# A change to a kernel

A Trainium2 kernel in raw Bass. Each change is traced through the code before it is run; then its result is given, and at the end why.

## The inputs

From the reference program:

~~~python
D_MODEL = 1024
BATCH = 1
SEQ = 256
DEPTH = 2
GRID_W = 64
CTX_LEN = 256
HEAD_DIM = 64
Q_BLOCK = 128
ROPE_THETA = 10000.0
EPS = 1e-6
M_INIT = -1e30
M_HEADS = 4
M_HEAD_DIM = 128
M_WIDTH = M_HEADS * M_HEAD_DIM
M_CHUNK = 128
CONV_K = 3
G_HEADS = 8
G_KV_HEADS = 2
W_HEADS = 8
W_KV_HEADS = 2
WINDOW = 128
N_HEADS = 8
NB_ROWS = 8
NB_COLS = 16
N_BRANCH = 4
BRANCH_WIDTH = 512
N_EXPERTS = 32
N_GROUPS = 4
EXPERTS_PER_GROUP = N_EXPERTS // N_GROUPS
TOP_K = 2
D_EXPERT = 512
MOE_BLOCK = 128
PROJ_WIDTHS = (M_WIDTH, M_WIDTH, M_WIDTH, M_WIDTH, 4 * M_HEADS,
               G_HEADS * HEAD_DIM, G_KV_HEADS * HEAD_DIM, G_KV_HEADS * HEAD_DIM,
               W_HEADS * HEAD_DIM, W_KV_HEADS * HEAD_DIM, W_KV_HEADS * HEAD_DIM,
               N_HEADS * HEAD_DIM, N_HEADS * HEAD_DIM, N_HEADS * HEAD_DIM,
               N_BRANCH * D_MODEL)
N_PROJ = sum(PROJ_WIDTHS)
kernel_name = 'hybrid_mlstm_gqa_swa_natten_moe_dit_block'
_drawn_inputs = setup_inputs
def setup_inputs(seed: int = 0) -> dict:
    key = jax.random.key(seed)
    ks = jax.random.split(key, 32)
    f32 = jnp.float32
    L, D = DEPTH, D_MODEL
    def nrm(k, shape, scale):
        return jax.random.normal(k, shape, f32) * scale
    gate_base = jnp.array([-1.0, 3.0], f32).reshape(1, 1, 2, 1)
    return {
        'x': nrm(ks[0], (BATCH, SEQ, D), 1.0),
        'c': nrm(ks[1], (BATCH, D), 1.0),
        'ctx': nrm(ks[2], (BATCH, CTX_LEN, D), 1.0),
        'c_ctx': nrm(ks[3], (D,), 1.0),
        'w_mod': nrm(ks[4], (L, D, 6 * D), 0.5 * D ** -0.5),
        'b_mod': nrm(ks[5], (L, 6 * D), 0.02),
        'norm1_g': 1.0 + nrm(ks[6], (L, D), 0.05),
        'norm2_g': 1.0 + nrm(ks[7], (L, D), 0.05),
        'w_in': nrm(ks[8], (L, D, N_PROJ), D ** -0.5),
        'm_conv_w': nrm(ks[9], (L, CONV_K, 2 * M_WIDTH), CONV_K ** -0.5),
        'm_conv_b': nrm(ks[10], (L, 2 * M_WIDTH), 0.02),
        'm_gate_b': gate_base + nrm(ks[11], (L, 2, 2, M_HEADS), 0.2),
        'm_norm_g': 1.0 + nrm(ks[12], (L, M_WIDTH), 0.05),
        'g_qnorm': 1.0 + nrm(ks[13], (L, HEAD_DIM), 0.05),
        'g_knorm': 1.0 + nrm(ks[14], (L, HEAD_DIM), 0.05),
        'w_sink': nrm(ks[15], (L, W_HEADS), 0.5),
        'n_rel_bias': nrm(ks[16], (L, N_HEADS, 2 * NB_ROWS - 1, 2 * NB_COLS - 1), 0.5),
        'w_branch': nrm(ks[17], (L, N_BRANCH, BRANCH_WIDTH, D), BRANCH_WIDTH ** -0.5),
        'w_out': nrm(ks[18], (L, D, D), D ** -0.5),
        'w_router': nrm(ks[19], (D, N_EXPERTS), D ** -0.5),
        'router_bias': nrm(ks[20], (N_EXPERTS,), 0.01),
        'e_gate': nrm(ks[21], (L, N_EXPERTS, D, D_EXPERT), D ** -0.5),
        'e_up': nrm(ks[22], (L, N_EXPERTS, D, D_EXPERT), D ** -0.5),
        'e_down': nrm(ks[23], (L, N_EXPERTS, D_EXPERT, D), D_EXPERT ** -0.5),
        'final_g': 1.0 + nrm(ks[24], (D,), 0.05),
    }
def setup_inputs(seed=0):
    import zlib
    import numpy as np
    out = dict(_drawn_inputs(seed))
    spreads = {}
    factors = {'m_conv_b': 12.215,
     'g_qnorm': 3.029,
     'g_knorm': 2.696,
     'w_sink': 30.399,
     'n_rel_bias': 3.141}
    for name, (base, spread) in spreads.items():
        noise = np.random.default_rng([zlib.crc32(name.encode()), seed]).standard_normal(out[name].shape)
        drawn = base * np.exp(spread * noise) if base else spread * noise
        out[name] = __import__('jax').numpy.asarray(drawn.astype(out[name].dtype))
    for name, factor in factors.items():
        out[name] = (out[name] * factor).astype(out[name].dtype)
    return out
~~~

## The kernel

This version passes the check below. Parts that the changes do not touch are left out, as marked.

~~~python
from contextlib import ExitStack
import numpy as np
import concourse.bass as bass
from concourse import mybir
F32 = mybir.dt.float32
I32 = mybir.dt.int32
U32 = mybir.dt.uint32
ALU = mybir.AluOpType
ACT = mybir.ActivationFunctionType
AX = mybir.AxisListType
P = 128
D = 1024
# ... lines 13 to 15 left out
L = 2
GRID_W = 64
HD = 64
MD = 128
MH = 4
KT_D = D // P
EXPERTS = 32
# ... lines 23 to 27 left out
RING = 6
N_SLOT = 3
SLOT = 4096
N_DENSE = 2
HALF = 64
# ... lines 33 to 37 left out
COL = {}
_at = 0
for _n, _w in WIDTHS:
    COL[_n] = _at
# ... lines 42 to 44 left out
TILED = (False, True)
# ... lines 46 to 88 left out
STAGES = "ADBC"
HOLD = {"A": 2}
PAIRS = 4
def q_tiles(l):
# ... lines 93 to 98 stand in the diff
    gate = [("gate" + b, ft) for ft in range(8)]
# ... lines 100 to 106 stand in the diff
    return (MH if b == "A" else PAIRS) * q_tiles(l)
def stage_steps(l, b):
    return n_items(l, b) + (2 + HOLD[b] if b == "A" else 1)
def due(l, b, i):
    steps, n = stage_steps(l, b), len(fill_groups(l, b))
    if b == "C":
        steps, i = steps - 1, i - 1
    return range(max(n * i // steps, 0), n * (i + 1) // steps)
def fill_step(l, b, group):
    k = fill_groups(l, b).index(group)
    return next(i for i in range(stage_steps(l, b)) if k in due(l, b, i))
# ... lines 118 to 121 left out
def plan_dense():
    order = []
    for l in range(L):
        qt = q_tiles(l)
        for name, count in (("mod_a", 4), ("ht", 8), ("mq", 4), ("mk", 4), ("mv", 4), ("mif", 4), ("mo", qt), ("cum", 4),
                            ("cb", 2)):
            order += [(l, name, i) for i in range(count)]
        for b in STAGES:
            n = n_items(l, b)
            after = {"D": "B", "B": "C"}.get(b)
            for i in range(stage_steps(l, b)):
                if b == "A" and i < n and spread_head(l, i) is not None:
# ... lines 134 to 139 stand in the diff
        order += [(l, "valC", i) for i in range(8)]
        outs = 2 if l < L - 1 else 1
        for name, t in (("out", 0), ("out", 1), ("out", 2), ("h2t", 0), ("out", 3), ("h2t", 1), ("h2t", 2), ("router", 0),
                        ("h2t", 3), ("router", 1), ("router", 2), ("router", 3)):
            count = {"out": outs, "h2t": 2, "router": 1}[name]
            order += [(l, name, count * t + i) for i in range(count)]
# ... lines 146 to 156 left out
def hybrid_moe_kernel(nc, ins, out):
    G = plan_dense()
    ITEMS = plan_items()
    ctx = ExitStack()
    with ctx:
        def sb(name, shape, dt=F32):
            return ctx.enter_context(nc.sbuf_tensor(name, shape, dt))
        def sem(name):
            return ctx.enter_context(nc.semaphore(name))
        ring = sb("ring", [P, RING, SLOT])
        X = sb("X", [P, 4, D])
        HT = sb("HT", [P, KT_D, TOK])
# ... lines 169 to 171 left out
        csil = sb("csil", [P, 2, KT_D])
# ... lines 173 to 188 left out
        ident, ones = const("ident"), const("ones")
# ... lines 190 to 192 left out
        def br(a, n):
            return scr[:, BR0 + a:BR0 + a + n]
# ... lines 195 to 212 left out
        WK = 8192
        CBS = br(WK, 2048).rearrange("p (b d n) -> p b d n", b=2, d=2)
        DW = scr[:, 0:2048].rearrange("p (b d n) -> p b d n", b=2, d=2)
        A_P = scr[:, 2048:3072].rearrange("p (b n) -> p b n", b=2)
        A_PT = scr[:, 3072:4096].rearrange("p (b n) -> p b n", b=2)
        A_TMP = DW[:, 0, 0, :]
        PB = br(WK, 1024).rearrange("p (b n) -> p b n", b=2)
        PTP = br(WK + 1024, 1024).rearrange("p (b n) -> p b n", b=2)
        EB = br(WK + 2048, 1536).rearrange("p (h n) -> p h n", h=4)
        TMP = br(6144, 512)
        MODA = br(0, 2048)
        G1 = br(5120, 1024)
# ... lines 225 to 232 stand in the diff
        YS = br(8192, 2048).rearrange("p (b n) -> p b n", b=2)
        XT = br(10240, 768)
        HT2 = br(11008, 256).rearrange("p (c n) -> p c n", c=2)
        SE = br(11264, 384)
# ... lines 237 to 239 left out
        OVA = HT[:, :, :].rearrange("p k n -> p (k n)")
        OVB = scr[:, 0:4096]
# ... lines 242 to 264 left out
        low = [ctx.enter_context(nc.psum_tensor(f"bank{i}", [P, 512], F32)) for i in range(4)]
        SP_ = ctx.enter_context(nc.psum_tensor("score_banks", [P, 2, 512], F32))
# ... lines 267 to 272 stand in the diff
                   for l in range(L)]
        c_loaded = sem("c_loaded")
# ... lines 275 to 277 left out
        w_full = [sem(f"w_full{i}") for i in range(RING)]
        dense_full = sem("dense_full")
# ... lines 280 to 282 left out
        pool_step = sem("pool_step")
        csil_ready = sem("csil_ready")
# ... lines 285 to 290 stand in the diff
        h2_sum_ready = sem("h2_sum_ready")
        h2_var_ready = sem("h2_var_ready")
# ... lines 293 to 312 left out
        o_ready = sem("o_ready")
# ... lines 314 to 330 left out
        h2_stored = sem("h2_stored")
# ... lines 332 to 342 left out
        g_full = sem("g_full")
        u_full = sem("u_full")
# ... lines 345 to 348 left out
        y_full = sem("y_full")
# ... lines 350 to 367 left out
        yg_full = [sem(f"yg_full{i}") for i in range(2)]
        yg_used = sem("yg_used")
# ... lines 370 to 398 stand in the diff
                    src = wb.rearrange("(k p) n -> p k n", p=P)
# ... lines 400 to 408 stand in the diff
            add_in("gq", qt)
# ... lines 410 to 432 stand in the diff
            return slot_view(slot, width)
        def expert_weights(eng, l, slot, i, width):
            eng.wait_ge(w_full[slot], 16 * first_use[l, slot] + 16 * i)
            return slot_view(slot, width)
        def stored_before(l):
            return 16 + sum((32 if TILED[m] else 16) * EXPERTS // 2 for m in range(l))
        def parity_count(a, par):
            return (a + 1 - par) // 2
        def wait_alone(eng, *waits):
            for s, v in waits:
                eng.wait_ge(s, v)
            eng.sem_inc(passed, 1)
# ... lines 445 to 451 left out
        def dense_wait(eng, g):
            eng.wait_ge(dense_full, g + 1)
            return ps[g % N_DENSE]
        block = ctx.enter_context(nc.Block())
        @block.sync
        def _(sp):
            sp.dma_start(craw[:, 0, :], ins["c"]).then_inc(c_loaded, 16)
# ... lines 459 to 476 stand in the diff
                    else:
                        src = ins[("e_gate", "e_up", "e_down")[c]][l, bass.ds(e, 1)]
                    src = src.rearrange("a (p k) n -> p (a k) n" if c < 2 else "a (k p) n -> p (a k) n", p=P)
                    sp.dma_start(slot_view(3 * par + c, 512 if c < 2 else D), src).then_inc(w_full[3 * par + c], 16)
# ... lines 481 to 493 stand in the diff
                    sp.dma_start(G1, ins["norm1_g"][l + 1].partition_broadcast(P)).then_inc(next_loaded, 16)
                else:
                    sp.dma_start(G1, ins["final_g"].partition_broadcast(P)).then_inc(next_loaded, 16)
                eb = l * EXPERTS
                if not TILED[l]:
                    with sp.Fori(1, EXPERTS // 2) as i:
                        for j in range(2):
                            sp.wait_ge(g_full, eb + 2 * i - 1 + j)
                            load_expert(0, 2 * i + j, j)
                            sp.wait_ge(u_full, eb + 2 * i - 1 + j)
                            load_expert(1, 2 * i + j, j)
                            sp.wait_ge(y_full, 2 * (eb + 2 * i - 1 + j))
                            load_expert(2, 2 * i + j, j)
                else:
                    def refill(e, par, down_too):
                        sp.wait_ge(g_full, eb + e + 1)
                        load_expert(0, e + 2, par)
                        sp.wait_ge(u_full, eb + e + 1)
                        load_expert(1, e + 2, par)
                        if down_too:
                            sp.wait_ge(y_full, 2 * (eb + e))
# ... lines 515 to 520 left out
                    sp.wait_ge(y_full, 2 * (eb + EXPERTS - 2))
# ... lines 522 to 524 left out
            sp.wait_ge(out_stored, 16)
        @block.gpsimd
        def _(pool):
# ... lines 528 to 531 left out
            def par(dst, src):
                pool.dma_start(dst, src).then_inc(par_loaded, 16)
                return 16
            pool.dma_start(MODA, ins["b_mod"][0, 0:2 * D].partition_broadcast(P)).then_inc(mod_loaded, 16)
            pool.dma_start(G1, ins["norm1_g"][0].partition_broadcast(P)).then_inc(mod_loaded, 16)
# ... lines 537 to 540 left out
            for l in range(L):
# ... lines 542 to 548 left out
                n_par += par(sink[:, l, :], ins["w_sink"][l].partition_broadcast(P))
            assert n_par == N_PAR
            pool.memset(zeros_i[:, :], 0).then_inc(slots_zero, 1)
            pool.wait_ge(slots_zero, 1)
            for l in range(L):
# ... lines 554 to 560 stand in the diff
                    pool.wait_ge(x_done, 4 * l)
                rel = ins["n_rel_bias"]
                for hh in range(2):
                    if hh:
                        pool.wait_ge(bias_used, l + 1)
                    for half in range(2):
                        for h in range(4):
                            off = ((l * 8 + hh * 4 + h) * REL_H + (4 + 1 - half)) * REL_W + NB_COLS - GRID_W
# ... lines 569 to 577 stand in the diff
                    pool.dma_start(h2_dram[l][t * PN:t * PN + PN, :], H2[0:PN, t, :]).then_inc(h2_stored, 16)
                pool.wait_ge(dest_ready, l + 1)
                pool.wait_ge(slots_cleared, 16 * sum(N_BLK))
# ... lines 581 to 586 left out
                pool.wait_ge(h2_stored, 64 * (l + 1))
# ... lines 588 to 651 left out
        def _(act):
# ... lines 653 to 661 left out
            for l in range(L):
                PN = rows(l)
# ... lines 664 to 870 left out
        def _(pe):
            emitted = [0]
            def dense(g, mms):
                assert g == emitted[0], (g, emitted)
                emitted[0] += 1
                if g >= N_DENSE:
                    pe.wait_ge(dense_free[g % N_DENSE], g // N_DENSE)
                bank = ps[g % N_DENSE]
                ins_ = mms(bank)
                ins_.then_inc(dense_full, 1)
            def project_features(l, name, w, tiles, cols):
                for j in tiles:
                    def mms(bank):
                        for k in range(KT_D):
                            m = pe.matmul(bank[:, 0:cols], w[:, k, j * P:j * P + P], HT[:, k, 0:cols],
                                          start=k == 0, stop=k == KT_D - 1)
                        return m
                    dense(G[l, name, j], mms)
            def project_tokens(l, name, w, tiles, width):
                for t in tiles:
                    def mms(bank):
                        for k in range(KT_D):
                            m = pe.matmul(bank[:, 0:width], HT[:, k, t * P:t * P + P], w[:, k, 0:width],
                                          start=k == 0, stop=k == KT_D - 1)
                        return m
                    dense(G[l, name, t], mms)
            n_ov = pe.alloc_register("pe_overflows")
            pe.reg_mov(n_ov, 0)
            for l in range(L):
# ... lines 900 to 909 stand in the diff
                        return m
                    dense(G[l, stage, j], mms)
                def transposes(g, srcs, pn=P):
                    def mms(bank):
                        for k, s in enumerate(srcs):
                            m = pe.transpose(bank[:, k * pn:k * pn + pn], s, ident[0:pn, 0:pn])
                        return m
# ... lines 917 to 935 left out
                for t in range(4):
                    def mms(bank):
                        for d, order in enumerate(((2, 3, 0, 1), (3, 2, 1, 0))):
                            upto = order[:order.index(t) + 1]
                            for s in upto:
                                tri = ones if s != t else (const("from_here"), const("up_to_here"))[d]
                                m = pe.matmul(bank[:, 4 * d:4 * d + 4], tri, lf[:, s, 4 * d:4 * d + 4],
                                              start=s == upto[0], stop=s == t)
                        return m
# ... lines 945 to 947 left out
                        def mms(bank):
                            for s in range(4):
                                m = pe.matmul(bank[:, s * P:s * P + P],
                                              cc[:, s, 4 * d + h:4 * d + h + 1].to_broadcast([P, P]), ident,
                                              start=True, stop=True)
                            return m
# ... lines 954 to 958 left out
                def operands_transposed(b):
                    pe.wait_ge(rot_ready, 2 * l + "BC".index(b) + 1)
# ... lines 961 to 963 left out
                def gate(b, ft):
                    w = weights(pe, (l, "gate" + b, ft // 4))
                    def mms(bank):
                        for k in range(KT_D):
                            m = pe.matmul(bank[:, 0:NQ], w[:, k, (ft % 4) * P:(ft % 4) * P + P], HT[:, k, 0:NQ],
                                          start=k == 0, stop=k == KT_D - 1)
                        return m
                    dense(G[l, "gate" + b, ft], mms)
                def value(b, ft):
                    if ft == 0 and b == "A":
                        evacuated(G[l, "otA", qt - 1])
                    elif ft == 0:
                        pe.wait_ge(o_ready, 4 * l + STAGES.index(b) + 1)
                    wb = weights(pe, (l, "val" + b))
                    def mms(bank):
                        for k in range(4):
                            m = pe.matmul(bank[:, 0:NQ], wb[:, k, ft * P:ft * P + P], OT[b][:, k, 0:NQ],
                                          start=k == 0, stop=k == 3)
                        return m
                    dense(G[l, "val" + b, ft], mms)
                def fill(b, groups):
                    for k in groups:
                        name, j = fill_groups(l, b)[k]
                        if name[:4] == "gate":
# ... lines 988 to 995 stand in the diff
                            project_tokens(l, name, weights(pe, (l, name)), (j,), 512)
                        elif name in ("gq", "wq"):
                            project_tokens(l, name, weights(pe, (l, name)), (j,), 512)
                        elif name in ("gkv", "wkv"):
                            project_tokens(l, name, weights(pe, (l, name[0] + "k")), (j,), 256)
                def pairs(b):
                    c0, todo = ITEMS[l, b]
# ... lines 1003 to 1024 left out
                    def values(i):
# ... lines 1026 to 1031 left out
                        for n_, s in enumerate(tiles):
                            for hf in range(2):
                                at = j * P + hf * HD if b == "D" else P + hf * HD
# ... lines 1035 to 1038 left out
                    for i in range(n + 1):
                        if i:
                            turn(i - 1)
                        if i < n:
# ... lines 1043 to 1048 stand in the diff
                        if i:
                            values(i - 1)
                        fill(b, groups[half:])
                def attention():
                    a0, todo = ITEMS[l, "A"]
# ... lines 1054 to 1064 left out
                    def turn(i):
# ... lines 1066 to 1070 left out
                        src = A_P[:, a % 2, :]
# ... lines 1072 to 1116 left out
                            def mms(bank):
                                for k in range(KT_D):
                                    m = pe.matmul(bank[:, :], MG[:, k, t * P:t * P + P], wo[n][:, k, :], start=k == 0, stop=k == KT_D - 1)
                                return m
                            dense(G[l, "out", 2 * t + n], mms)
                    else:
                        def mms(bank):
                            for k in range(KT_D):
                                for n in range(2):
                                    m = pe.matmul(bank[n * HALF:n * HALF + HALF, :], MG[:, k, t * HALF:t * HALF + HALF], wo[n][:, k, :],
                                                  start=k == 0, stop=k == KT_D - 1)
                            return m
# ... lines 1129 to 1136 left out
                    def mms(bank):
                        for k in range(KT_D):
                            m = pe.matmul(bank[0:PN, 0:EXPERTS], HT[:, k, t * PN:t * PN + PN], w_router[:, k, :],
                                          start=k == 0, stop=k == KT_D - 1)
                        return m
# ... lines 1142 to 1156 left out
                    def mms(bank):
                        for s in range(t + 1):
                            tri = ones if s < t else const("before")
                            m = pe.matmul(bank[0:PN, 0:EXPERTS], tri[0:PN, 0:PN], M[:, s, :], start=s == 0, stop=s == t)
                        return m
# ... lines 1162 to 1263 left out
                with pe.If(most > cap):
                    with pe.Fori(1, N_BLK[l]) as b:
                        with pe.Fori(0, EXPERTS) as e:
                            have = pe.value_load(cnt_i[0:1, l, bass.ds(e, 1)], min_val=0, max_val=TOK)
                            with pe.If(have > b * cap):
# ... lines 1269 to 1283 left out
                                else:
                                    pe.sem_inc(ov_ht, 1)
# ... lines 1286 to 1290 left out
        def _(dve):
# ... lines 1292 to 1294 left out
            def free(g, ins_):
                ins_.then_inc(dense_free[g % N_DENSE], 1)
# ... lines 1297 to 1302 stand in the diff
                    dst = CS[stage][:, :, s * HALF:s * HALF + HALF]
                    last = dve.tensor_copy(dst, csil[:, s, :].unsqueeze(2).to_broadcast([P, KT_D, HALF]))
                last.then_inc(cs_ready, 1)
            def add_output(l, t):
                PN = rows(l)
# ... lines 1308 to 1311 left out
                dve.tensor_tensor(y0, y0, GA2[0:PN, :], ALU.mult).then_inc(yg_used, 1)
# ... lines 1313 to 1315 left out
            for l in range(L):
                PN = rows(l)
                qt = q_tiles(l)
                NQ = qt * P
                def modulated(dst, pn, t, scale, shift, done):
                    step(dve.scalar_tensor_tensor(out=dst[0:pn, t, :], in0=X[0:pn, t, :], scalar=rstd[0:pn, t:t + 1],
                                                  in1=scale[0:pn, :], op0=ALU.mult, op1=ALU.mult))
                    dve.tensor_tensor(dst[0:pn, t, :], dst[0:pn, t, :], shift[0:pn, :], ALU.add).then_inc(done, 1)
                def mod_a(n):
                    g = G[l, "mod_a", n]
                    bank = dense_wait(dve, g)
                    if n == 0:
                        if l:
                            dve.wait_ge(next_loaded, 32 * l)
                        else:
                            dve.wait_ge(mod_loaded, 32)
# ... lines 1332 to 1452 left out
                for t in range(qt):
                    for h in range(MH):
                        o_ = O[:, t, h * MD:(h + 1) * MD]
                        last = dve.scalar_tensor_tensor(out=o_, in0=o_, scalar=hrs[:, 4 * t + h:4 * t + h + 1],
# ... lines 1457 to 1460 left out
                dve.sem_inc(o_ready, 1)
# ... lines 1462 to 1467 left out
                def value(b, ft):
                    i = STAGES.index(b)
                    n = 32 * l + 8 * i + ft
                    g, gate = G[l, "val" + b, ft], G[l, "gate" + b, ft]
                    bank = dense_wait(dve, g)
                    dve.wait_ge(dense_free[gate % N_DENSE], gate // N_DENSE + 1)
                    if i == 0:
                        free_step(g, dve.scalar_tensor_tensor(out=SG[:, ft, 0:NQ], in0=SG[:, ft, 0:NQ], scalar=1.0,
                                                              in1=bank[:, 0:NQ], op0=ALU.add, op1=ALU.mult))
                        dve.tensor_copy(mixed(MG[:, ft, :]), natural(SG[:, ft, :])).then_inc(mg_done, 1)
                    else:
                        free_step(g, dve.scalar_tensor_tensor(out=SG[:, ft, 0:NQ], in0=SG[:, ft, 0:NQ], scalar=1.0,
# ... lines 1480 to 1499 stand in the diff
                    cb, sb_ = (a_.unsqueeze(1).to_broadcast([P, nh, 32]) for a_ in (c, s))
                    w = nh * 32
# ... lines 1502 to 1519 left out
                parts = qt + 4
                var_at = fill_step(l, "D", ("gkv", 3)) + 1
                rate = -(-parts // (n_items(l, "D") - var_at - 2))
                def prepare_normed(i):
                    RT = SET["B"]["RT"]
                    sq = RT[:, :, :].rearrange("p a n -> p (a n)")
                    for p in range(parts):
                        x, nh, t, gi, key = raw_part("B", p)
# ... lines 1528 to 1561 left out
                def attention(b):
                    c0, todo = ITEMS[l, b]
                    n = len(todo)
                    def peaks(i):
# ... lines 1566 to 1590 left out
                        if b == "C":
                            step(dve.scalar_tensor_tensor(out=nms[:, cols], in0=nm[:, cols], scalar=0.125,
                                                          in1=nsink[:, l, j:j + 5:4], op0=ALU.mult, op1=ALU.min))
                            last = dve.tensor_tensor(esink[:, cols], nms[:, cols], sink[:, l, j:j + 5:4], ALU.add)
                        else:
                            last = dve.tensor_scalar(nms[:, cols], nm[:, cols], 0.125, None, ALU.mult)
                        last.then_inc(pair_peak, 1)
                    def normalise(i):
# ... lines 1599 to 1606 left out
                        for hf in range(2):
                            last = dve.tensor_scalar(PB[:, hf, 0:w], PB[:, hf, 0:w], rden[:, hf:hf + 1], None, ALU.mult)
                        last.then_inc(pair_p, 1)
# ... lines 1610 to 1614 left out
                    for i in range(n + 1):
                        if i < n:
                            peaks(i)
                        if b == "D":
                            prepare_normed(i)
                        if b == "B":
# ... lines 1621 to 1626 stand in the diff
                        if i:
                            outputs(i - 1)
                        if i == n:
# ... lines 1630 to 1643 stand in the diff
                        bank = dense_wait(dve, g)
                        cols = slice(n * 512, n * 512 + 512)
                        src = bank[0:PN, :] if l < L - 1 else bank[n * HALF:n * HALF + HALF, :]
                        last = dve.scalar_tensor_tensor(out=TMP[0:PN, :], in0=src, scalar=0.5,
# ... lines 1648 to 1653 left out
                    dve.sem_inc(x_mid, 1)
# ... lines 1655 to 1671 left out
                SCO, SEL, SELM, OH = r4(0, 32), r4(128, 32), r4(256, 32), (r4(384, 32), r4(512, 32))
# ... lines 1673 to 1855 left out
~~~

## The check

Each version is built for the chip and then run in the instruction-level simulator with its race detector on. The run must end, and the outputs must be finite and agree with the reference within bounds. A version can fail by a data race, a semaphore race, a deadlock, NaN or inf, wrong values, a read of memory that it has not written, or a refusal by the build. The simulator fills memory that was never written with NaN and refuses most reads of bytes that still belong to an earlier tile. The race detector takes semaphore waits and drains, with what follows from them, as order. Queue order serves between TensorE's matmuls and transposes, except in the row-tile case below; on another engine it does not order a compute instruction's write after an earlier compute instruction's read, whatever the distance. It also counts as data races, when nothing orders them, two engines on one PSUM bank and 32-partition quadrant, reads included; two matmuls from different row tiles of one tiling mode into one bank and quadrant; and two Pool instructions in which different Q7 cores both read or both write the same 16 partitions, the cores being counted from each operand's start partition. A wait on an engine's compute instruction covers its earlier compute instructions. Most reads of SBUF or PSUM bytes last written under another tensor's name are refused, padding included.

## Change 1, to the kernel above

~~~diff
--- before.py
+++ after.py
@@ -93,6 +93,30 @@
     return 4 if l < L - 1 else 2
 def rows(l):
     return P if l < L - 1 else HALF
+def sum_blocks(l, b):
+    if b not in "BC":
+        return []
+    todo = [(l, n) for n in range(4, 12)]
+    half = len(todo) // 2
+    return todo[:half] if b == "B" else todo[half:]
+def sum_index(l, b, j):
+    return sum(len(sum_blocks(m, c)) for m in range(l + 1) for c in STAGES
+               if m < l or STAGES.index(c) < STAGES.index(b)) + j
+def sum_span(l, b, j):
+    steps, n = stage_steps(l, b) - 1, len(sum_blocks(l, b))
+    return j * steps // n, (j + 1) * steps // n
+def sum_list(l, b, j):
+    m, n = sum_blocks(l, b)[j]
+    return [(k, part) for k in range(KT_D if m < L - 1 else KT_D // 2) for part in range(2)]
+def ops_before(l, b, j):
+    return sum(len(sum_list(*key)) for key in sum_order()[:sum_index(l, b, j)])
+def sum_order():
+    return [(l, b, j) for l in range(L) for b in "BC" for j in range(len(sum_blocks(l, b)))]
+def prev_sum(at):
+    l, b, j = sum_order()[at - 1]
+    return l, "sum" + b, j
+def sums_at(l, b, i):
+    return [j for j in range(len(sum_blocks(l, b))) if sum_span(l, b, j)[1] == i]
 def fill_groups(l, b):
     qt = q_tiles(l)
     value = [("val" + STAGES[STAGES.index(b) - 1], ft) for ft in range(8)]
@@ -100,7 +124,7 @@
     if b == "A":
         return [(n, j) for n in ("nq", "nk", "nv") for j in range(4)] + gate
     if b == "C":
-        return value + gate + [("mod_b", n) for n in range(8)]
+        return value + gate
     q, kv = ("gq", "gkv") if b == "D" else ("wq", "wkv")
     return [(q, t) for t in range(qt)] + [(kv, t) for t in range(4)] + value + gate
 def n_items(l, b):
@@ -134,6 +158,7 @@
                     order += [(l, "cb", 2 * spread_head(l, i) + d) for d in range(2)]
                 if after and i == n:
                     order += [(l, "qt" + after, t) for t in range(qt)] + [(l, "kt" + after, 0)]
+                order += [(l, "sum" + b, j) for j in sums_at(l, b, i)]
                 order += [(l,) + fill_groups(l, b)[k] for k in due(l, b, i)]
             if b == "A":
                 order += [(l, "otA", t) for t in range(qt)]
@@ -225,8 +250,9 @@
         MODB = br(0, 3072)
         G2 = br(3072, 1024)
         GA2 = br(4096, 1024)
-        CS = {"mod_a": br(2048, 1024).rearrange("p (k m) -> p k m", k=KT_D),
-              "mod_b": br(5120, 1024).rearrange("p (k m) -> p k m", k=KT_D)}
+        CS = {"mod_a": br(2048, 1024).rearrange("p (k m) -> p k m", k=KT_D)}
+        ACC = br(WK + 2048, 1024).rearrange("p (s n) -> p s n", s=2)
+        ROW = br(WK + 3072, 512)
         RTR = br(0, 2400)
         HID = br(3328, 768).rearrange("p (b n) -> p b n", b=2)
         XE = br(6144, 2048).rearrange("p (b n) -> p b n", b=2)
@@ -267,6 +293,7 @@
         PT_ = ctx.enter_context(nc.psum_tensor("turned_banks", [P, 2, 512], F32))
         ps = low + [SP_[:, i, :] for i in range(2)] + [PT_[:, i, :] for i in range(2)]
         h2_dram = [nc.dram_tensor(f"h2_{l}", [4 * rows(l), D], F32, kind="Internal").ap() for l in range(L)]
+        mod_dram = [nc.dram_tensor(f"mod_{l}", [2, 6 * D], F32, kind="Internal").ap() for l in range(L)]
         slot_dram = [nc.dram_tensor(f"slot_{l}", [N_BLK[l] * CAP[l] * EXPERTS, 1], I32, kind="Internal").ap()
                      for l in range(L)]
         ys_dram = [nc.dram_tensor(f"ys_{l}", [N_BLK[l] * CAP[l] * EXPERTS, D], F32, kind="Internal").ap()
@@ -285,6 +312,12 @@
         cs_ready = sem("cs_ready")
         mod_loaded = sem("mod_loaded")
         next_loaded = sem("next_loaded")
+        acc_step = sem("acc_step")
+        half_full = [sem(f"half_full{i}") for i in range(2)]
+        acc_ready = sem("acc_ready")
+        row_loaded = sem("row_loaded")
+        row_ready = sem("row_ready")
+        row_stored = sem("row_stored")
         ss_ready = sem("ss_ready")
         var_ready = sem("var_ready")
         std_ready = sem("std_ready")
@@ -370,29 +403,48 @@
         x_done = sem("x_done")
         fin_ready = sem("fin_ready")
         out_stored = sem("out_stored")
+        def slot_view(slot, width):
+            k = SLOT // 512 if width <= 512 else SLOT // width
+            return ring[:, slot, 0:k * width].rearrange("p (k n) -> p k n", k=k)
+        def half_view(hf):
+            return ring[:, N_SLOT - 1, hf * (SLOT // 2):(hf + 1) * (SLOT // 2)].rearrange("p (k n) -> p k n", k=4)
         blocks = []
         BLOCK = {}
+        HALF_BLOCK = {}
         used = [0] * RING
+        half_used = [0, 0]
         first_use = {}
-        def add_block(key, src, width, done):
-            slot = sum(1 for k in BLOCK if k[0] == key[0]) % N_SLOT
-            parts = src if isinstance(src, list) else [(slice(0, P), src)]
-            used[slot] += len(parts)
-            BLOCK[key] = (slot, 16 * used[slot], width)
-            blocks.append((slot, parts, width, done))
+        last_users = {}
         def kview(ap, a, b):
             return ap.rearrange("(k p) n -> p k n", p=P)[:, :, a:b]
         for l in range(L):
             qt = q_tiles(l)
-            def upto(stage, n, l=l):
-                return (dense_full, G[l, stage, n - 1] + 1)
+            expert = EXPERTS * l - 1
+            user = [(-2, (s, v) if l else None) for s, v in ((g_full, expert), (u_full, expert), (y_full, 2 * expert))]
+            todo = []
+            def when(name, j):
+                for b in STAGES:
+                    if (name, j) in fill_groups(l, b):
+                        return 100 * STAGES.index(b) + fill_step(l, b, (name, j))
+                return 1000 if name in ("valC", "out") else -1
+            def add_block(key, src, width, stage, n, slot=None, l=l):
+                if slot is None:
+                    slot = sum(1 for k in BLOCK if k[0] == l) % (2 if key[1] in LATE else N_SLOT)
+                parts = src if isinstance(src, list) else [(slice(0, P), src)]
+                used[slot] += len(parts)
+                BLOCK[key] = (slot, 16 * used[slot], width)
+                free_at, wait = user[slot]
+                for rows_, part in parts:
+                    todo.append((free_at, len(todo), slot_view(slot, width)[rows_], part, wait, w_full[slot]))
+                user[slot] = (when(stage, n - 1), (dense_full, G[l, stage, n - 1] + 1))
+            LATE = ("wq", "wk", "valD", "gateB", "valB", "gateC", "valC", "out")
             w_in, w_mod = ins["w_in"][l], ins["w_mod"][l]
             def add_in(name, n, width=512, stage=None):
-                add_block((l, name), kview(w_in, COL[name], COL[name] + width), width, upto(stage or name, n))
+                add_block((l, name), kview(w_in, COL[name], COL[name] + width), width, stage or name, n)
             def add_gates(b):
                 for n in range(2):
                     a = COL["gate"] + BRANCHES.index(b) * D + n * 512
-                    add_block((l, "gate" + b, n), kview(w_in, a, a + 512), 512, upto("gate" + b, 4 * n + 4))
+                    add_block((l, "gate" + b, n), kview(w_in, a, a + 512), 512, "gate" + b, 4 * n + 4)
             def add_value(b):
                 wb = ins["w_branch"][l, BRANCHES.index(b)]
                 if b in "AD":
@@ -400,9 +452,9 @@
                 else:
                     src = [(slice(s_ * HALF, s_ * HALF + HALF), wb[s_ * 256:s_ * 256 + 256, :].rearrange("(j c) n -> c j n", j=4))
                            for s_ in range(2)]
-                add_block((l, "val" + b), src, D, upto("val" + b, 8))
+                add_block((l, "val" + b), src, D, "val" + b, 8)
             for n in range(4):
-                add_block((l, "mod", n), kview(w_mod, n * 512, n * 512 + 512), 512, upto("mod_a", n + 1))
+                add_block((l, "mod", n), kview(w_mod, n * 512, n * 512 + 512), 512, "mod_a", n + 1)
             for name, n in (("mq", 4), ("mk", 4), ("mv", 4), ("mo", qt), ("nq", 4), ("nk", 4), ("nv", 4)):
                 add_in(name, n)
             add_gates("A")
@@ -410,23 +462,35 @@
             add_in("gk", 4, 256, "gkv")
             add_value("A")
             add_gates("D")
+            half_user = [user[N_SLOT - 1]] * 2
+            for b in "BC":
+                for j in range(len(sum_blocks(l, b))):
+                    m, n = sum_blocks(l, b)[j]
+                    first, last = sum_span(l, b, j)
+                    for hf in range(2):
+                        half_used[hf] += 1
+                        HALF_BLOCK[l, b, j, hf] = 16 * half_used[hf]
+                        src = ins["w_mod"][m][hf * 512:hf * 512 + 512, n * 512:n * 512 + 512].rearrange("(k p) n -> p k n", p=P)
+                        free_at, wait = half_user[hf]
+                        todo.append((free_at, len(todo), half_view(hf), src, wait, half_full[hf]))
+                        half_user[hf] = (100 * STAGES.index(b) + first + (last - first) * (hf + 1) / 2,
+                                         (acc_step, ops_before(l, b, j) + len(sum_list(l, b, j)) * (hf + 1) // 2))
+            user[N_SLOT - 1] = half_user[1]
             add_in("wq", qt)
             add_in("wk", 4, 256, "wkv")
             add_value("D")
             add_gates("B")
             add_value("B")
             add_gates("C")
-            for n in range(4, 12):
-                add_block((l, "mod", n), kview(w_mod, n * 512, n * 512 + 512), 512, upto("mod_b", n - 3))
             add_value("C")
             for n in range(2):
-                add_block((l, "out", n), kview(ins["w_out"][l], n * 512, n * 512 + 512), 512, upto("out", 7 + n if l < L - 1 else 4))
+                slot = (1 - BLOCK[l, "valC"][0], N_SLOT - 1)[n]
+                add_block((l, "out", n), kview(ins["w_out"][l], n * 512, n * 512 + 512), 512, "out", 7 + n if l < L - 1 else 4, slot)
+            blocks.append([b[2:] for b in sorted(todo, key=lambda b: b[:2])])
+            last_users[l] = sorted([(user[slot][1], slot) for slot in range(N_SLOT)], key=lambda u: u[0][1])
             for slot in range(RING):
                 first_use[l, slot] = used[slot] + 1
                 used[slot] += EXPERTS // 2
-        def slot_view(slot, width):
-            k = SLOT // 512 if width <= 512 else SLOT // width
-            return ring[:, slot, 0:k * width].rearrange("p (k n) -> p k n", k=k)
         def weights(eng, key):
             slot, count, width = BLOCK[key]
             eng.wait_ge(w_full[slot], count)
@@ -459,18 +523,11 @@
             sp.dma_start(craw[:, 1, :], ins["c_ctx"]).then_inc(c_loaded, 16)
             sp.dma_start(X[0:HALF, :, :], ins["x"][0].rearrange("(t p) d -> p t d", p=HALF)).then_inc(x_loaded, 16)
             sp.dma_start(X[HALF:P, :, :], ins["ctx"][0].rearrange("(t p) d -> p t d", p=HALF)).then_inc(x_loaded, 16)
-            n_blocks = len(blocks) // L
             for l in range(L):
-                for n in range(l * n_blocks, (l + 1) * n_blocks):
-                    slot, parts, width, _done = blocks[n]
-                    if n >= l * n_blocks + N_SLOT:
-                        s, v = blocks[n - N_SLOT][3]
-                        sp.wait_ge(s, v)
-                    elif l:
-                        s, v = ((g_full, EXPERTS * l - 1), (u_full, EXPERTS * l - 1), (y_full, 2 * (EXPERTS * l - 1)))[slot]
-                        sp.wait_ge(s, v)
-                    for rows_, src in parts:
-                        sp.dma_start(slot_view(slot, width)[rows_], src).then_inc(w_full[slot], 16)
+                for dst, src, wait, arrived in blocks[l]:
+                    if wait:
+                        sp.wait_ge(*wait)
+                    sp.dma_start(dst, src).then_inc(arrived, 16)
                 def load_expert(c, e, par):
                     if isinstance(e, int):
                         src = ins[("e_gate", "e_up", "e_down")[c]][l, e:e + 1]
@@ -481,13 +538,9 @@
                 sp.wait_ge(mg_done, 32 * (l + 1))
                 for c in (1, 2):
                     load_expert(c, 1, 1)
-                last3 = sorted(blocks[(l + 1) * n_blocks - N_SLOT:(l + 1) * n_blocks], key=lambda b_: b_[3][1])
-                for slot, _src, _width, (s, v) in last3:
+                for (s, v), slot in last_users[l]:
                     sp.wait_ge(s, v)
                     load_expert(slot, 0, 0)
-                sp.wait_ge(dense_full, G[l, "h2t", 7] + 1)
-                sp.wait_ge(h2_stored, 64 * (l + 1))
-                load_expert(0, 1, 1)
                 sp.wait_ge(dest_ready, l + 1)
                 if l + 1 < L:
                     sp.dma_start(MODA, ins["b_mod"][l + 1, 0:2 * D].partition_broadcast(P)).then_inc(next_loaded, 16)
@@ -554,7 +607,6 @@
                 table = slot_dram[l].rearrange("(b r e) o -> r b (e o)", r=CAP[l], e=EXPERTS)
                 for b in range(N_BLK[l]):
                     pool.dma_start(table[:, b, :], zeros_i[0:CAP[l], :]).then_inc(slots_cleared, 16)
-            gathered = [0, 0]
             for l in range(L):
                 PN = rows(l)
                 if l:
@@ -569,9 +621,26 @@
                             src = bass.AP(rel.tensor, rel.offset + off, [[1, GRID_W], [REL_W, 6], [1, GRID_W]])
                             dst = EB[half * HALF:half * HALF + HALF, h, :].rearrange("p (r c) -> p r c", r=6)
                             pool.dma_start(dst, src).then_inc(bias_loaded, 16)
-                pool.wait_ge(o_ready, 4 * l + 3)
-                pool.dma_start(MODB, ins["b_mod"][l, 2 * D:5 * D].partition_broadcast(P)).then_inc(mod_loaded, 16)
-                pool.dma_start(GA2, ins["b_mod"][l, 5 * D:6 * D].partition_broadcast(P)).then_inc(mod_loaded, 16)
+                def load_row(b, j):
+                    m, n = sum_blocks(l, b)[j]
+                    pool.dma_start(ROW, ins["b_mod"][m, n * 512:n * 512 + 512].partition_broadcast(P)).then_inc(row_loaded, 16)
+                def store_row(b, j):
+                    m, n = sum_blocks(l, b)[j]
+                    at = sum_index(l, b, j)
+                    pool.wait_ge(row_ready, at + 1)
+                    for s_ in range(2):
+                        pool.dma_start(mod_dram[m][s_:s_ + 1, n * 512:n * 512 + 512],
+                                       ROW[s_ * HALF:s_ * HALF + 1, :]).then_inc(row_stored, 16)
+                    pool.wait_ge(row_stored, 32 * (at + 1))
+                pool.wait_ge(o_ready, 4 * l + 2)
+                for b in "BC":
+                    for j in range(len(sum_blocks(l, b))):
+                        load_row(b, j)
+                        store_row(b, j)
+                for s_ in range(2 if l < L - 1 else 1):
+                    rows_ = slice(s_ * HALF, s_ * HALF + HALF)
+                    pool.dma_start(MODB[rows_, :], mod_dram[l][s_, 2 * D:5 * D].partition_broadcast(HALF)).then_inc(mod_loaded, 16)
+                    pool.dma_start(GA2[rows_, :], mod_dram[l][s_, 5 * D:6 * D].partition_broadcast(HALF)).then_inc(mod_loaded, 16)
                 pool.dma_start(G2, ins["norm2_g"][l].partition_broadcast(P)).then_inc(mod_loaded, 16)
                 for t in range(4):
                     pool.wait_ge(h2_ready, 4 * l + t + 1)
@@ -900,10 +969,20 @@
                 PN = rows(l)
                 qt = q_tiles(l)
                 NQ = qt * P
+                def modulation_sum(b, j):
+                    pe.wait_ge(acc_ready, sum_index(l, b, j) + 1)
+                    both = l < L - 1
+                    def mms(bank):
+                        for s in range(2):
+                            at = s * HALF if both else 0
+                            m = pe.matmul(bank[at:at + HALF, :], ones[:, 0:HALF], ACC[:, s, :],
+                                          start=both or s == 0, stop=both or s == 1)
+                        return m
+                    dense(G[l, "sum" + b, j], mms)
                 def modulation(stage, j):
                     cs = CS[stage]
-                    pe.wait_ge(cs_ready, 2 * l + (1 if stage == "mod_a" else 2))
-                    w = weights(pe, (l, "mod", j + (4 if stage == "mod_b" else 0)))
+                    pe.wait_ge(cs_ready, l + 1)
+                    w = weights(pe, (l, "mod", j))
                     def mms(bank):
                         for k in range(KT_D):
                             m = pe.matmul(bank[:, :], cs[:, k, :], w[:, k, :], start=k == 0, stop=k == KT_D - 1)
@@ -988,8 +1067,6 @@
                             gate(b, j)
                         elif name[:3] == "val":
                             value(name[3], j)
-                        elif name == "mod_b":
-                            modulation("mod_b", j)
                         elif name in ("nq", "nk"):
                             project_features(l, name, weights(pe, (l, name)), (j,), NQ if name == "nq" else TOK)
                         elif name == "nv":
@@ -1043,6 +1120,8 @@
                             scores(i)
                         if i == n and b in "DB":
                             operands_transposed("B" if b == "D" else "C")
+                        for j in sums_at(l, b, i):
+                            modulation_sum(b, j)
                         groups = due(l, b, i)
                         half = (len(groups) + 1) // 2
                         fill(b, groups[:half])
@@ -1297,6 +1376,7 @@
             def free_step(g, ins_):
                 ins_.then_inc(dense_free[g % N_DENSE], 1)
                 dve.wait_ge(dense_free[g % N_DENSE], g // N_DENSE + 1)
+            sum_ops = [0]
             dve.wait_ge(csil_ready, 1)
             def spread_c(stage):
                 for s in range(2):
@@ -1480,20 +1560,45 @@
                                                               in1=bank[:, 0:NQ], op0=ALU.add, op1=ALU.mult))
                         dve.tensor_tensor(mixed(MG[:, ft, :]), mixed(MG[:, ft, :]), natural(SG[:, ft, :]), ALU.add).then_inc(mg_done, 1)
                         dve.wait_ge(mg_done, n + 1)
-                def mod_b(n):
-                    g = G[l, "mod_b", n]
-                    bank = dense_wait(dve, g)
-                    if n == 0:
-                        dve.wait_ge(mod_loaded, 32 + 48 * (l + 1))
-                    dst = MODB[:, n * 512:n * 512 + 512] if n < 6 else GA2[:, (n - 6) * 512:(n - 6) * 512 + 512]
-                    free_step(g, dve.tensor_tensor(dst, dst, bank[:, :], ALU.add))
+                def accumulate(b, j, ops):
+                    at = sum_index(l, b, j)
+                    both = l < L - 1
+                    for k, part in ops:
+                        if k == 0 and part == 0 and at:
+                            g = G[prev_sum(at)]
+                            dve.wait_ge(dense_full, g + 1)
+                        if sum_ops[0] >= 2:
+                            dve.wait_ge(acc_step, sum_ops[0] - 1)
+                        acc = ACC[:, part, :]
+                        c = csil[:, part if both else 0, (k if both else 2 * k + part):(k if both else 2 * k + part) + 1]
+                        row = k if both else 2 * k + part
+                        hf = row // 4
+                        dve.wait_ge(half_full[hf], HALF_BLOCK[l, b, j, hf])
+                        x = half_view(hf)[:, row % 4, :]
+                        if k == 0:
+                            m = dve.tensor_scalar(acc, x, c, None, ALU.mult)
+                        else:
+                            m = dve.scalar_tensor_tensor(out=acc, in0=x, scalar=c, in1=acc, op0=ALU.mult, op1=ALU.add)
+                        m.then_inc(acc_step, 1)
+                        sum_ops[0] += 1
+                    if ops[-1] == sum_list(l, b, j)[-1]:
+                        dve.wait_ge(acc_step, sum_ops[0])
+                        dve.sem_inc(acc_ready, 1)
+                def sum_rows(b, i):
+                    for j in sums_at(l, b, i):
+                        at = sum_index(l, b, j)
+                        both = l < L - 1
+                        pn = P if both else HALF
+                        g = G[l, "sum" + b, j]
+                        bank = dense_wait(dve, g)
+                        dve.wait_ge(row_loaded, 16 * (at + 1))
+                        free_step(g, dve.tensor_tensor(ROW[0:pn, :], ROW[0:pn, :], bank[0:pn, :], ALU.add))
+                        dve.sem_inc(row_ready, 1)
                 def fill(b, groups):
                     for k in groups:
                         name, j = fill_groups(l, b)[k]
                         if name[:3] == "val":
                             value(name[3], j)
-                        elif name == "mod_b":
-                            mod_b(j)
                 def rope(x, c, s, nh, RT):
                     xv = x.rearrange("p (h i two) -> p h i two", h=nh, two=2)
                     x0, x1 = xv[:, :, :, 0], xv[:, :, :, 1]
@@ -1621,6 +1726,7 @@
                             prepare_plain(i)
                         if i < n:
                             normalise(i)
+                        sum_rows(b, i)
                         groups = due(l, b, i)
                         half = (len(groups) + 1) // 2
                         fill(b, groups[:half])
@@ -1630,14 +1736,21 @@
                             dve.wait_ge(pair_done, c0 + n)
                             dve.sem_inc(o_ready, 1)
                         fill(b, groups[half:])
+                        for j in range(len(sum_blocks(l, b))):
+                            first, last = sum_span(l, b, j)
+                            ops, width = sum_list(l, b, j), last - first
+                            part = ops[len(ops) * (i - first) // width:len(ops) * (i - first + 1) // width] if first <= i < last else []
+                            if part:
+                                accumulate(b, j, part)
                 attention("D")
                 attention("B")
-                spread_c("mod_b")
                 attention("C")
                 for ft in range(8):
                     value("C", ft)
+                dve.wait_ge(mod_loaded, 32 + 80 * l + (80 if l < L - 1 else 48))
                 GA1, SH2, SC2 = (MODB[:, k * D:(k + 1) * D] for k in range(3))
-                step(dve.scalar_tensor_tensor(out=SC2, in0=SC2, scalar=1.0, in1=G2, op0=ALU.add, op1=ALU.mult))
+                step(dve.scalar_tensor_tensor(out=SC2[0:PN, :], in0=SC2[0:PN, :], scalar=1.0, in1=G2[0:PN, :],
+                                              op0=ALU.add, op1=ALU.mult))
                 def residual(t):
                     for n in range(2):
                         g = G[l, "out", 2 * t + n] if l < L - 1 else G[l, "out", t]
~~~

### Trace

1. The hunks, in the diff's order.
   - `sum_blocks`, `sum_index`, `sum_span` and related helpers are new. `mod_b` leaves `fill_groups`, and the plan gains `sumB` and `sumC`.
   - `CS["mod_b"]` goes. `ACC` (scr, br 10240..11264) and `ROW` (11264..11776) arrive.
   - `mod_dram` and the semaphores `acc_step`, `half_full[2]`, `acc_ready`, `row_loaded`, `row_ready`, `row_stored` are new.
   - Block planning becomes a sorted `todo`, with late blocks on ring slots 0 and 1 and modulation halves in slot 2.
   - The SP loop issues `blocks[l]`. The hand-over to experts uses `last_users`, and three lines after it are deleted.
   - Pool drops `gathered`, loads and stores `ROW`, then fills MODB, GA2 and G2.
   - PE gains `modulation_sum`. `cs_ready` becomes `l + 1`.
   - DVE gains `accumulate` and `sum_rows`, loses `mod_b`, and waits on `mod_loaded` once.

2. Spans. In layer 0 `n_items` is 16 for B and C, so the spans are (0,4), (4,8), (8,12), (12,16) and the sums fall at i = 4, 8, 12, 16. In layer 1 n is 8, with sums at 2, 4, 6, 8. Both loops run to i = n. PE emits transposes, then sums, then fills, which is the plan's order. The assert on `emitted` holds.

3. Does `accumulate` read `ACC` before the previous write lands? Op s waits for `acc_step` >= s-1, so ops 0..s-2 are complete, and op s-2 has the same part. The Trainium skill's VectorE page says a same-engine read after write needs a semaphore, and this wait is one. In layer 0, iteration 0 does ops 0..3 and iteration 3 does ops 12..15, after which comes a wait for all 16 and the `acc_ready` increment. The next block's first op waits for `dense_full` of the previous sum, so PE has read `ACC`.

4. Arithmetic. In layer 0 part 0 uses `csil[:,0,k]` and part 1 `csil[:,1,k]`, with rows k = 0..7 and half k//4. PE writes bank rows 0:64 and 64:128, each with start and stop set, in separate quadrants. In layer 1 row = 2k+part covers 0..7, and both matmuls accumulate into 0:64 with start only on the first. That matches the old sum over k.

5. Half refills. Half 0 of the next block waits for 8 of 16 ops, which is after iteration 1, and rows 0..3 are exactly ops 0..7. Half 1 waits for all 16. In layer 1 the counts are 4 and 8. Each `half_full` has one DMA outstanding, because its successor waits on ops that themselves waited for it. No mix of increments arises.

6. Can the sorted SP queue block itself? A half with free time f waits on DVE work of iterations before f. Regular blocks needed by then have smaller free times. For layer 0 the B halves after the first two sit at 202, 204, 206 and so on, and a block freed at step 205 goes between them. No cycle appears in B or C.

7. `ROW` traffic. Pool waits for `o_ready` 4l+2, after D, so `EB` (10240..11776) has lost its readers. It loads (`row_loaded` +16), DVE adds and completes through `free_step`, `row_ready` rises, and two one-row stores follow. Then `row_stored` >= 32(at+1) gates both the next load and the later DRAM reads. Other users of these columns in lines 195 to 212 are not printed.

8. `mod_loaded`. Layer 0 reaches 32 + 32 + 32 + 16 = 112, and the wait is 32 + 0 + 80 = 112. Layer 1 adds 48, and the wait is 32 + 80 + 48 = 160. Only rows 0:64 of MODB are refilled in layer 1, and the printed SC2 update is limited to PN = 64. The counts agree.

9. Slots at the end of a layer. `valC` takes one of slots 0 and 1, `out` 0 takes the other, and `out` 1 takes slot 2 after the last `acc_step`. `last_users` therefore holds three `dense_full` waits, and `load_expert(slot, 0, 0)` fills slots 0, 1 and 2 with expert 0.

10. Expert 1 (par 1) needs slots 3, 4 and 5. `for c in (1, 2): load_expert(c, 1, 1)` fills 4 and 5. Slot 3, its gate matrix, was filled by `load_expert(0, 1, 1)` after the waits on `h2t` 7 and `h2_stored`. The diff has all three lines with a minus. Is the load added elsewhere, perhaps in `blocks[l]`? `todo` receives only `slot_view(slot, ...)` with slot in 0..2, or `half_view` of slot 2. No added line calls `load_expert(0, 1, 1)`, and Pool's added lines write no ring slot.

11. Who else raises `w_full[3]`? In layer 0 (`TILED[0]` False) the SP loop starts at i = 1. With j = 0 it waits for `g_full` >= 1 and loads expert 2 into slot 0. With j = 1 it waits for `g_full` >= 2 before `load_expert(0, 3, 1)`, the first DMA into slot 3. `g_full` = 2 requires expert 1's gate work.

12. The consumer waits in `expert_weights`: `16 * first_use[l, slot] + 16 * i`. `used[3]` is 0 in layer 0, so `first_use` is 1, and expert 1 (i = 0 of its parity) needs `w_full[3]` >= 16. The semaphore stays at 0. PE waits for a load that SP issues only after `g_full` reaches 2, and `g_full` rises only after that gate work. The counting by `used[slot] += EXPERTS // 2` still assumes 16 loads on slot 3, while only 15 are now issued. The consumer loop itself is not printed, but the refill waits at eb + 2i - 1 + j fix its pace.

13. Remaining places. `cs_ready` rises once per layer with only the `mod_a` spread left, matching `l + 1`. Operands of `tensor_scalar` and `scalar_tensor_tensor` are SBUF tensors with a [P,1] scalar, which is legal.

14. Forecast. The accumulation, row and slot-2 schedules close on the printed lines. The missing load of expert 1's gate matrix is met on every schedule in layer 0: PE and SP wait on each other in the expert loop, and the run should stop there. A race in unprinted scratch users is only possible. A hang is expected.

Verdict before the run: it deadlocks (chance of passing: 4 in 100).

### Result

The version deadlocked.

~~~text
DeadlockException: Deadlock detected!
simulate(): machine quiescent with 40 timeline(s) still parked — deadlock:
  Core 0: PE waits for SP, SP waits for PE.
  The program has branches, so an instruction said to be still to come may never run.
  Core 0: PE is stuck at I-5215 (Matmult, kernel.py:1267): w_full3 (Sem107) is 0 and must be >= 16. SP I-187 (DMACopy, kernel.p
~~~

## Trying a fix

Steps 10 to 12 found this. PE's parked `Matmult` waits for `w_full3` >= 16, expert 1's gate matrix, and the value 0 shows that no DMA filled slot 3. SP's cut entry fits the refill waits of step 11. The deleted load and its two guards must return.

~~~diff
--- before.py
+++ after.py
@@ -542,4 +542,7 @@
                     sp.wait_ge(s, v)
                     load_expert(slot, 0, 0)
+                sp.wait_ge(dense_full, G[l, "h2t", 7] + 1)
+                sp.wait_ge(h2_stored, 64 * (l + 1))
+                load_expert(0, 1, 1)
                 sp.wait_ge(dest_ready, l + 1)
                 if l + 1 < L:
~~~

Slot 3 again gets 16 loads per layer, so `first_use` and the semaphore agree. Both waits depend on work ahead of the experts, and `h2_stored` reaches 64 per layer from four stores; neither needs this load. The new slot-2 sharing and the `ACC` and `ROW` columns have not been run to the end of a layer's check, so a hidden race or wrong value in left-out lines is the remaining risk. Chance of passing: 86 in 100.

The patched version passed the check.

The pass confirms that the patch cures the fault: expert 1's gate matrix is loaded again. The patched version was not run on a chip. The patch takes back only the deletion of those three lines and keeps the rest of the change. No run tested the two waits apart from the load, so their need is not proven.

## Why change 1 failed

The rule that decides the case comes from the code and the message: a wait whose missing increment can come only from an instruction that itself waits for the waiter's later work is never met. Before the change, the three deleted lines protected this point, because SP issued expert 1's gate load before it entered the expert loop.

The two waits restored before it order the write after `h2t` 7 and the `h2_stored` DMAs. They likely protect storage shared with slot 3, whose declaration is not printed.

A chip would hang too: the Trainium skill's page on debugging hangs lists unsatisfiable semaphore waits as a cause. That is not run.

The trace in hindsight. The forecast was right, and by the true cause. Steps 10, 11 and 12 decided the case, and they hold. Step 12 rested on a consumer loop that is left out, and the message confirms its wait. Step 7's claim that `EB` had lost its readers, step 13's count of `cs_ready` and part of step 6's ordering argument rested on left-out or unworked lines. The patched version keeps those same lines, so the simulator pass settles these doubts for the checker only.

To carry over. When a change removes or moves an instruction that raises a semaphore, list the waits that counted on it, and check that each can still be met by increments that do not themselves depend on the waiter's later work. For a buffer slot this means that its first load must not wait for the work that consumes that load.
